# Layer with two gated linear recurrent mixers and a gated feed-forward

A Trainium2 kernel in Tile, and a series of changes to it. Each change is traced through the code, then its result is given.

The kernel keeps a 512 by 1024 activation on chip and passes it through two recurrent mixers in four chunks of 128 tokens, a merge, an output projection and a gated feed-forward network. Most weights arrive by DMA in `wload`, are split by ScalarE and VectorE into a high and a low part, and TensorE forms each of their products as three matmuls into PSUM. Working tiles rotate by tag: `dct` has nine slots, `hct` seven and `out` one, while PSUM gives three banks to `mm`, three to `dps` and two to `hps`. Five decay tiles, `early_e`, are computed ahead of time in `hct` and consumed later by the level loop of `hg_attn(0)`, and some projections are staged through DRAM (`early_q`, `early_g`, `early_b`). Dependencies between tile accesses order the engines, and a slot passes on only when every access to its earlier tile has finished.

## The inputs

The reference program's inputs, by name, type and shape:

~~~text
x: float32 [1, 512, 1024]
hg_lower_bounds: float32 [1, 512]
pre_mix_w: float32 [1, 1024]
w_in: float32 [1, 1024, 6152]
hg_norm_w: float32 [1, 128]
conv_w: float32 [1, 4, 1536]
dn_a_log: float32 [1, 4]
dn_dt_bias: float32 [1, 4]
dn_norm_w: float32 [1, 128]
w_o_hg: float32 [1, 512, 1024]
w_o_dn: float32 [1, 512, 1024]
w_out: float32 [1, 1024, 1024]
post_mix_w: float32 [1, 1024]
pre_ffn_w: float32 [1, 1024]
w_gate_up: float32 [1, 1024, 5632]
w_down: float32 [1, 2816, 1024]
post_ffn_w: float32 [1, 1024]
~~~

## The kernel

This version passes the check below. Parts that the changes do not touch are left out, as marked.

~~~python
import math
from contextlib import ExitStack, nullcontext
import numpy as np
import concourse.bass as bass
import concourse.tile as tile
from concourse import mybir
F32 = mybir.dt.float32
F32R = mybir.dt.float32r
BF16 = mybir.dt.bfloat16
U32 = mybir.dt.uint32
AF = mybir.ActivationFunctionType
ALU = mybir.AluOpType
P = 128
S = 512
D = 1024
KD = D // P
NC_ = S // P
NH = 4
DFF = 2816
NF = DFF // P
EPS = 1e-6
NEG = -30000.0
HG_LEVELS = (64, 32, 16, 8, 4, 2, 1)
HG_MASKS = (16, 8, 4, 2, 1)
OFF = dict(hg_q=0, hg_f=512, hg_i=1024, hg_g=1536, dn_q=2048, dn_k=2560, dn_v=3072,
           dn_g=3584, dn_ab=4096, m_a=4104, m_b=5128)
ORDER = ["dn_k", "dn_q", "hg_f", "dn_v", "hg_q", "dn_g", "hg_g", "m_b0", "m_b1", "m_a0", "m_a1"]
def _cols(name):
    if name in ("m_a0", "m_b0"):
        return OFF[name[:3]]
    if name in ("m_a1", "m_b1"):
        return OFF[name[:3]] + 512
    return OFF[name]
class K:
    def __init__(self, ctx, nc, tc, I, out):
        self.nc, self.tc, self.I, self.out = nc, tc, I, out
        e = ctx.enter_context
        self.cp = e(tc.tile_pool(name="cp", bufs=1))
        self.wp = e(tc.tile_pool(name="wp", bufs=1))
        self.bp = e(tc.tile_pool(name="bp", bufs=1))
        self.tp = e(tc.tile_pool(name="tp", bufs=1))
        self.dp = e(tc.tile_pool(name="dp", bufs=1, space=bass.MemoryType.DRAM))
        self.ps = e(tc.tile_pool(name="ps", bufs=1, space=bass.MemoryType.PSUM))
        self.n = self.ncol = self.nraw = 0
        self.log = {}
    def name(self, s):
        self.n += 1
        return f"{s}_{self.n}"
    def slot(self, i, shape, dt=F32):
        return self.bp.tile(shape, dt, tag=f"s{i}", name=self.name(f"s{i}"), bufs=1)
    def dct(self, shape=(P, NH, P), dt=F32):
        return self.tp.tile(list(shape), dt, tag="dct", name=self.name("dct"), bufs=9)
    def hct(self, shape=(P, NH, P), dt=F32):
        return self.tp.tile(list(shape), dt, tag="hct", name=self.name("hct"), bufs=7)
    def spill(self):
        return self.tp.tile([P, 512], F32, tag="out", name=self.name("out"), bufs=1)
    def st(self):
        return self.tp.tile([P, NH, P], F32, tag="st", name=self.name("st"), bufs=3)
    def sm(self, shape, bufs=1):
        nm = self.name("sm")
        return self.cp.tile(shape, F32, tag=nm, name=nm, bufs=1)
    def col(self):
        if self.ncol % 16 == 0:
            self.cols = self.sm([P, 16])
        self.ncol += 1
        return self.cols[:, (self.ncol - 1) % 16:(self.ncol - 1) % 16 + 1]
    def bank(self, tag, bufs, shape):
        return self.ps.tile(list(shape), F32, tag=tag, name=self.name(tag), bufs=bufs)
    def mm_ps(self, shape=(P, 512)):
        return self.bank("mm", 3, shape)
    def dps(self, shape=(P, NH, P)):
        return self.bank("dps", 3, shape)
    def hps(self, shape=(P, NH, P)):
        return self.bank("hps", 2, shape)
    def wload(self, src, shape):
        nc = self.nc
        n = shape[1] * shape[2]
        with self.tc.high_priority():
            raw = self.wp.tile([P, 1040], F32, tag="raw", name=self.name("raw"), bufs=2)
            hi = self.wp.tile([P, 1040], F32R, tag="whi", name=self.name("whi"), bufs=3)
            lo = self.wp.tile([P, 1040], F32R, tag="wlo", name=self.name("wlo"), bufs=3)
            nc.sync.dma_start(out=raw[:, :n], in_=src)
            nc.scalar.copy(hi[:, :n], raw[:, :n])
            nc.vector.tensor_tensor(out=lo[:, :n], in0=raw[:, :n], in1=hi[:, :n].bitcast(F32),
                                    op=ALU.subtract)
        r = lambda t: t[:, :n].rearrange("p (a b) -> p a b", a=shape[1])
        return r(hi), r(lo)
    def mm3(self, ps, lh, ll, rh, rl, start, stop):
        mm = self.nc.tensor.matmul
        return [mm(ps, lh, rh, start=start, stop=False), mm(ps, lh, rl, start=False, stop=False),
                mm(ps, ll, rh, start=False, stop=stop)]
    def split(self, hi, lo, src, eng=None):
        self.nc.scalar.copy(hi, src)
        self.tt(lo, src, hi.bitcast(F32), ALU.subtract, eng)
    def dense_in(self, name, evac, x=None, fts=range(4)):
        xh, xl = x or (self.xhi, self.xlo)
        for ft in fts:
            wh, wl = self.wload(self.I["w_in_a"][ORDER.index(name) * 4 + ft], (P, KD, P))
            ps = self.mm_ps()
            for k in range(KD):
                for m in self.mm3(ps, wh[:, k, :], wl[:, k, :], xh[k // 4][:, k % 4, :], xl[k // 4][:, k % 4, :],
                                  k == 0, k == KD - 1):
                    self.log.setdefault(name, []).append(m)
            with self.tc.high_priority():
                evac(ft, ps)
        return m
    def sigmoid(self, out, in_, tmp=None):
        a = self.nc.scalar.activation
        t = tmp if tmp is not None else out
        a(t, in_, AF.Exp, scale=-1.0)
        a(t, t, AF.Ln, bias=self.one)
        a(out, t, AF.Exp, scale=-1.0)
    def tt(self, out, a, b, op, eng=None):
        (eng or self.nc.vector).tensor_tensor(out=out, in0=a, in1=b, op=op)
    def stt(self, out, a, s, b, op0, op1):
        self.nc.vector.scalar_tensor_tensor(out=out, in0=a, scalar=s, in1=b, op0=op0, op1=op1)
    def consts(self):
        nc, I = self.nc, self.I
        nc.scalar.preload_act_table_set("natural_log_exp_and_others")
        self.onesr = self.cp.tile([P, P], F32R, name="onesr")
        self.first = nc.vector.memset(self.onesr.bitcast(F32), 1.0)
        self.one = self.cp.tile([P, 1], F32, name="one")
        nc.vector.memset(self.one, 1.0)
        self.eps = self.cp.tile([P, 1], F32, name="eps")
        nc.vector.memset(self.eps, EPS)
        self.lnqs = self.cp.tile([P, 1], F32, name="lnqs")
        nc.vector.memset(self.lnqs, -0.5 * math.log(128.0))
        self.pmw = self.cp.tile([P, KD], F32, name="pmw")
        nc.gpsimd.dma_start(out=self.pmw, in_=I["pre_mix_w"])
        ncm = 3 + len(HG_MASKS)
        self.cm = self.cp.tile([P, ncm, P], F32, name="cm")
        self.ident, self.triu, self.negm = (self.cm[:, i, :] for i in range(3))
        self.hgm = {h: self.cm[:, 3 + i, :] for i, h in enumerate(HG_MASKS)}
        self.cw = self.cp.tile([P, 12, 4], F32, name="cw")
        self.hnw = self.cp.tile([P, 1], F32, name="hnw")
        self.dnw = self.cp.tile([P, 1], F32, name="dnw")
        self.albc = self.cp.tile([P, 2, 4], F32, name="albc")
        self.lbraw = self.cp.tile([P, 4], F32, name="lbraw")
    def load_consts(self):
        nc, I = self.nc, self.I
        nc.sync.dma_start(out=self.cm[:, 1:], in_=I["cmat"][:, 1:])
        nc.gpsimd.dma_start(out=self.cw, in_=I["conv_w"])
        nc.gpsimd.dma_start(out=self.hnw, in_=I["hg_norm_w"])
        nc.gpsimd.dma_start(out=self.dnw, in_=I["dn_norm_w"])
        nc.gpsimd.dma_start(out=self.lbraw, in_=I["hg_lower_bounds"])
        nc.gpsimd.dma_start(out=self.albc[:, 0, :], in_=I["dn_a_log"].partition_broadcast(P))
        nc.gpsimd.dma_start(out=self.albc[:, 1, :], in_=I["dn_dt_bias"].partition_broadcast(P))
    def start(self):
        nc, I = self.nc, self.I
        V, A = nc.vector, nc.scalar
# ... lines 151 to 158 left out
        for k in range(KD):
# ... lines 160 to 162 left out
            if k % 2 == 0:
                raw, hi, lo = (self.wp.tile([P, 1040], F32 if t == "raw" else F32R, tag=t, name=self.name(t), bufs=n)
# ... lines 165 to 180 left out
        for c in range(NC_):
            junk = self.dct((P, 1024), BF16)
            A.activation(junk, xt[c // 2][:, c % 2, :], AF.Square, accum_out=self.ssq[:, c:c + 1])
        self.load_consts()
# ... lines 185 to 188 left out
        pa = [self.mm_ps() for _ in range(2)]
        pb = [self.hps((P, 512)) for _ in range(2)] + [self.dps((P, 512)) for _ in range(2)]
        for k in range(KD):
            wh, wl = ws[k]
# ... lines 193 to 208 left out
        for c in range(NC_):
            rb = self.dct((P, P))
            self.lastv = V.tensor_copy(rb, self.rstd[:, c:c + 1].to_broadcast([P, P]))
            nc.tensor.matmul(rp[:, c * P:c * P + P], rb, self.ident, start=True, stop=True)
        self.rbc = self.dct((P, 512))
        self.lasta = A.copy(self.rbc, rp)
        self.xr, self.u = xr, (uhi, ulo)
    def normalise(self):
        self.xhi = [self.slot(i, [P, 4, S], F32R) for i in range(2)]
        self.xlo = [self.slot(2 + i, [P, 4, S], F32R) for i in range(2)]
        for k in range(KD):
            g, j = k // 4, k % 4
            x, h, pw = self.xr[g][:, j, :], self.xhi[g][:, j, :], self.pmw[:, k:k + 1]
            self.tt(x, x, self.rbc, ALU.mult, self.nc.gpsimd)
            self.nc.scalar.activation(h, x, AF.Copy, scale=pw)
            self.stt(self.xlo[g][:, j, :], x, pw, h.bitcast(F32), ALU.mult, ALU.subtract)
    def small_hg(self):
        nc = self.nc
        V, A = nc.vector, nc.scalar
# ... lines 228 to 246 left out
    def gates(self):
        nc = self.nc
        V, A = nc.vector, nc.scalar
# ... lines 250 to 277 left out
        gd = self.dp.tile([16 * P], F32, name="gd")
# ... lines 279 to 281 left out
    def gates_late(self):
        V, A = self.nc.vector, self.nc.scalar
        self.gl = self.sm([P, NC_, 4])
        V.tensor_copy(self.gl, self.gb[:, :, :, P - 1])
        self.egl = self.sm([P, NC_, 4])
        A.activation(self.egl, self.gl, AF.Exp)
        self.kdw = self.sm([P, NC_, 4])
        self.tt(self.kdw, self.gl, self.Gm.rearrange("p (c h) -> p c h", c=NC_), ALU.subtract)
        A.activation(self.kdw, self.kdw, AF.Exp)
    def conv_evac(self, y, base, scale=None):
        def f(h, ps):
            if scale is not None:
                t = self.dct((P, 512))
                self.tt(t, ps, scale, ALU.mult)
                ps = t
            w = lambda j: self.cw[:, base + h, j:j + 1]
            self.nc.scalar.activation(y[:, h, :], ps, AF.Copy, scale=w(3))
            for s in (1, 2, 3):
                self.stt(y[:, h, s:], ps[:, :S - s], w(3 - s), y[:, h, s:], ALU.mult, ALU.add)
        return f
    def silu(self, y):
        for h in range(0, NH, 2):
            t = self.dct((P, 512)), self.dct((P, 512))
            for i in range(2):
                self.sigmoid(t[i], y[:, h + i, :])
                self.tt(y[:, h + i, :], y[:, h + i, :], t[i], ALU.mult)
    def colsum(self, sq, ct, ps, n=512, after=None):
        hi, lo = ct((P, n), F32R), ct((P, n), F32R)
        self.split(hi, lo, sq)
        ps = ps((P, n))
        with self.tc.issue_after(after.ins) if after else nullcontext():
            self.nc.tensor.matmul(ps, self.onesr, hi, start=True, stop=False)
            self.nc.tensor.matmul(ps, self.onesr, lo, start=False, stop=True)
        return ps
    def l2(self, y, qscale, after):
        nc = self.nc
        A = nc.scalar
        for h in range(NH):
            t = self.dct((P, 512))
            A.activation(t, y[:, h, :], AF.Square)
            ps = self.colsum(t, self.dct, self.dps, after=after[h])
            A.activation(t, ps, AF.Ln, bias=self.eps)
            e = A.activation(t, t, AF.Exp, scale=-0.5, bias=self.lnqs) if qscale else \
                A.activation(t, t, AF.Exp, scale=-0.5)
            m = nc.vector.tensor_tensor(out=y[:, h, :], in0=y[:, h, :], in1=t, op=ALU.mult)
        return e, m
    def dn_scratch(self):
        nc = self.nc
        z = self.dct((P, P))
        with self.tc.issue_after(self.gdma.ins):
            nc.gpsimd.memset(z, 0.0)
        t3 = [self.dp.tile([NC_ * NH, P + 1, P], F32, name=f"scr{i}") for i in range(3)]
        self.full = [t[:, :P, :].rearrange("h j i -> j h i") for t in t3]
        self.blk = lambda i, d, m, n, s=1: bass.AP(t3[i].tensor, t3[i].offset + d,
                                                   [[32 * P + 32, 4 * NC_ * NH], [s * P, m], [1, n]])
        nc.gpsimd.dma_start(out=self.full[2], in_=z.unsqueeze(1).to_broadcast([P, NC_ * NH, P]))
    def dn_decay(self, c):
        lm = self.dct()
        gmb = self.Gm[:, c * 4:c * 4 + 4].unsqueeze(2).to_broadcast([P, NH, P])
        self.tt(lm, self.gb[:, c], gmb, ALU.subtract)
        self.stt(lm, lm, 0.0, self.negm.unsqueeze(1).to_broadcast([P, NH, P]), ALU.min, ALU.add)
        self.nc.scalar.activation(lm, lm, AF.Exp)
        return lm
# ... lines 345 to 359 left out
    def dn_kk(self, c):
        nc = self.nc
        cs = slice(c * P, c * P + P)
        lm = self.dn_decay(c)
        ps = self.dps()
        for h in range(NH):
            nc.tensor.matmul(ps[:, h, :], self.kT[:, h, cs], self.kT[:, h, cs], start=True, stop=True)
        self.tt(self.B[:, c], ps, lm, ALU.mult)
    def dn_sub(self, Bb, R, tmp):
        nc = self.nc
        V = nc.vector
# ... lines 371 to 386 left out
    def dn_inv(self, between):
        nc = self.nc
        A, T = nc.scalar, nc.tensor
        CS = range(NC_)
        B, U = ([x[:, c] for c in CS] for x in (self.B, self.U))
# ... lines 392 to 395 left out
        def products(*lst):
            with now(), self.tc.issue_after(next(between).ins):
                for o, l, r in lst:
                    T.matmul(o, l, r, start=True, stop=True)
# ... lines 400 to 406 left out
        for c in CS:
            ps = self.dps()
            P1.append(self.dct())
            for L, H in halves:
                products(*((ps[H, h, :32], B[c][L, h, H], Tm[c][L, h, L]) for h in range(NH)))
# ... lines 412 to 420 left out
        for c in CS:
            ps = self.dps()
            with now(), self.tc.issue_after(next(between).ins):
                for h in range(NH):
                    T.transpose(ps[:64, h, :64], U[c][:64, h, :64], self.ident[:64, :64])
            Tm[c] = self.dct()
            with now():
                A.copy(Tm[c][:64, :, :64], ps[:64, :, :64])
        H = slice(64, P)
        L = slice(0, 64)
        P1 = []
        for c in CS:
            ps = self.dps()
            products(*((ps[H, h, L], B[c][L, h, H], Tm[c][L, h, L]) for h in range(NH)))
            P1.append(self.dct())
            with now():
                A.copy(P1[c][H, :, L], ps[H, :, L])
# ... lines 438 to 442 left out
    def dn_prep(self, c):
        nc = self.nc
        A, T = nc.scalar, nc.tensor
# ... lines 446 to 459 left out
    def dn_step(self, c):
        nc = self.nc
        V, A, T = nc.vector, nc.scalar, nc.tensor
# ... lines 463 to 469 left out
        Y = self.dct()
        A.copy(Y, ps)
        ps = self.dps()
        for h in range(NH):
            T.matmul(ps[:, h, :], self.U[:, c, h, :], Y[:, h, :], start=True, stop=True)
        w = self.dct()
        A.copy(w, ps)
        o = self.dps()
# ... lines 478 to 482 left out
        if c < NC_ - 1:
            ps = self.dps()
            for h in range(NH):
                T.matmul(ps[:, h, :], self.gb[:, c, h, :], w[:, h, :], start=True, stop=True)
            Sn = self.st()
            if c:
                for h in range(NH):
                    self.stt(Sn[:, h, :], self.Sd[:, h, :], self.egl[:, c, h:h + 1], ps[:, h, :],
                             ALU.mult, ALU.add)
            else:
                V.tensor_copy(Sn, ps)
            self.Sd = Sn
        return self.head_norm(c, o, self.gdn, self.odn, self.dct, self.dps)
    def head_norm(self, c, o, gate, dst, ct, ps):
        nc = self.nc
        A = nc.scalar
        cs = slice(c * P, c * P + P)
        r = ct((P, 512))
        A.activation(r, o.rearrange("p h t -> p (h t)"), AF.Square)
        og = ct()
        self.tt(og, o, gate[:, :, cs], ALU.mult)
        yield
        sp = self.colsum(r, ct, ps)
        A.activation(r, sp, AF.Ln, scale=1.0 / P, bias=self.eps)
        A.activation(r, r, AF.Exp, scale=-0.5)
        self.tt(og, og, r.rearrange("p (h t) -> p h t", h=NH), ALU.mult)
        hi, lo = dst
        self.split(hi[:, :, cs], lo[:, :, cs], og)
    def hg_prep(self):
        nc = self.nc
        V, A = nc.vector, nc.scalar
        f = self.hf
        self.hk = self.slot(13, [P, NC_, NH, P])
        for c in range(NC_):
            fc, kc = f[:, c], self.hk[:, c]
            e = self.hct()
            A.activation(e, fc, AF.Abs)
            A.activation(e, e, AF.Exp, scale=-1.0)
            A.activation(e, e, AF.Ln, bias=self.one)
            self.stt(kc, fc, 0.0, e, ALU.max, ALU.add)
            self.stt(fc, fc, 0.0, e, ALU.min, ALU.subtract)
            z = self.hct()
            for h in range(NH):
                A.activation(kc[:, h, :], kc[:, h, :], AF.Exp, scale=-1.0, bias=self.ln1m[:, h:h + 1])
                A.activation(z[:, h, :], fc[:, h, :], AF.Abs, bias=self.dAB[:, h:h + 1])
                V.tensor_scalar(out=fc[:, h, :], in0=fc[:, h, :], scalar1=self.ln1m[:, h:h + 1],
                                scalar2=self.lnlb[:, h:h + 1], op0=ALU.add, op1=ALU.max)
            A.activation(z, z, AF.Exp, scale=-1.0)
            A.activation(z, z, AF.Ln, bias=self.one)
            self.tt(z, z, fc, ALU.add)
            for h in range(NH):
                V.tensor_tensor_scan(out=fc[:, h, :], data0=self.onesr.bitcast(F32), data1=z[:, h, :], initial=0.0,
                                     op0=ALU.mult, op1=ALU.add)
    def hg_decay(self, c, lev):
        v = lambda x: x.rearrange("p h (n two t) -> p (h n) two t", two=2, t=lev)
        n = NH * P // (2 * lev)
        E = self.hct()
        Ev, bv, kv = v(E), v(self.hf[:, c]), v(self.hk[:, c])
        ref = bv[:, :, 0, lev - 1:lev].to_broadcast([P, n, lev])
        self.tt(Ev[:, :, 1, :], bv[:, :, 1, :], ref, ALU.subtract, self.nc.gpsimd)
        self.tt(Ev[:, :, 0, :], ref, bv[:, :, 0, :], ALU.subtract, self.nc.gpsimd)
        self.nc.scalar.activation(E, E, AF.Exp)
        self.tt(Ev[:, :, 0, :], Ev[:, :, 0, :], kv[:, :, 0, :], ALU.mult)
        return E
    def hg_attn(self, c, out, decays={}):
        nc = self.nc
        V, A, T = nc.vector, nc.scalar, nc.tensor
        b, k, q = self.hf[:, c], self.hk[:, c], self.hq[:, c]
        AT = self.hct()
        out.append(AT)
        pr = self.dct()
        self.tt(pr, k, q, ALU.mult, nc.gpsimd)
        ps = self.colsum(pr.rearrange("p h t -> p (h t)"), self.dct, self.hps)
        self.tt(AT, ps.rearrange("p (h t) -> p h t", h=NH), self.ident.unsqueeze(1).to_broadcast([P, NH, P]), ALU.mult)
        v = lambda x: x.rearrange("p h (n two) -> p h n two", two=2)
        bv, qv, kv, av = v(b), v(q), v(k), v(AT)
        E = self.dct((P, NH, 64))
        self.tt(E, bv[:, :, :, 1], bv[:, :, :, 0], ALU.subtract, nc.gpsimd)
        A.activation(E, E, AF.Exp)
        self.tt(E, E, qv[:, :, :, 1], ALU.mult)
        self.tt(E, E, kv[:, :, :, 0], ALU.mult)
        ps = self.colsum(E.rearrange("p h n -> p (h n)"), self.dct, self.hps, 256)
        V.copy_predicated(av[:, :, :, 1], self.hgm[1].rearrange("p (n two) -> p n two", two=2)[:, :, 1].bitcast(U32)
                          .unsqueeze(1).to_broadcast([P, NH, 64]), ps.rearrange("p (h n) -> p h n", h=NH))
        yield
        for lev in HG_LEVELS[:-1]:
            v = lambda x: x.rearrange("p h (n two t) -> p (h n) two t", two=2, t=lev)
            E = decays[lev] if lev in decays else self.hg_decay(c, lev)
            Ev, qv = v(E), v(q)
            self.tt(Ev[:, :, 1, :], Ev[:, :, 1, :], qv[:, :, 1, :], ALU.mult)
            ps = self.hps()
            if lev >= 32:
                for i in range(0, P, 2 * lev):
                    for h in range(NH):
                        T.matmul(ps[i:i + lev, h, :lev], E[:, h, i:i + lev], E[:, h, i + lev:i + 2 * lev],
                                 start=True, stop=True)
                    A.copy(AT[i:i + lev, :, i + lev:i + 2 * lev], ps[i:i + lev, :, :lev])
                yield
                continue
            for h in range(NH):
                T.matmul(ps[:, h, :], E[:, h, :], E[:, h, :], start=True, stop=True)
            V.copy_predicated(AT, self.hgm[lev].bitcast(U32).unsqueeze(1).to_broadcast([P, NH, P]), ps)
            yield
    def hg_step(self, c, AT):
        nc = self.nc
        V, A, T = nc.vector, nc.scalar, nc.tensor
        b, k, q = self.hf[:, c], self.hk[:, c], self.hq[:, c]
        vv = lambda h: self.vhg[:, c, h * P:h * P + P]
        o = self.dps()
        for h in range(NH):
            T.matmul(o[:, h, :], vv(h), AT[:, h, :], start=(h == 0), stop=(c == 0), skip_group_check=True)
        if c < NC_ - 1:
            kd = self.dct()
            self.tt(kd, b[:, :, P - 1:P].to_broadcast([P, NH, P]), b, ALU.subtract, nc.gpsimd)
            A.activation(kd, kd, AF.Exp)
            self.tt(kd, kd, k, ALU.mult)
            ps = self.dps()
            for h in range(NH):
                T.transpose(ps[:, h, :], kd[:, h, :], self.ident)
            kt = self.dct()
            A.copy(kt, ps)
            ps = self.dps()
            for h in range(NH):
                T.matmul(ps[:, h, :], kt[:, h, :], vv(h), start=True, stop=True)
        A.activation(b, b, AF.Exp)
        if c:
            self.tt(q, q, b, ALU.mult)
            for h in range(NH):
                T.matmul(o[:, h, :], self.Sh[:, h, :], q[:, h, :], start=False, stop=True, skip_group_check=True)
        if c < NC_ - 1:
            Sn = self.st()
            if c:
                for h in range(NH):
                    self.stt(Sn[:, h, :], self.Sh[:, h, :], b[:, h, P - 1:P], ps[:, h, :],
                             ALU.mult, ALU.add)
            else:
                V.tensor_copy(Sn, ps)
            self.Sh = Sn
        return self.head_norm(c, o, self.ghg, self.ohg, self.dct, self.dps)
    def gate_evac(self, g, w):
        def f(h, ps):
            t = g[:, h, :]
            self.sigmoid(t, ps)
            self.stt(t, ps, w, t, ALU.mult, ALU.mult)
        return f
    def mixers(self):
        nc = self.nc
        V, A = nc.vector, nc.scalar
        cm = lambda t: (lambda h, ps: A.copy(t[:, :, h, :], ps.rearrange("p (c t) -> p c t", c=NC_)))
        run = lambda g: [None for _ in g]
        self.kT = self.slot(11, [P, NH, S])
        self.dense_in("dn_k", self.conv_evac(self.kT, 4, self.rbc), self.u)
        self.normalise()
        with self.tc.issue_after(self.lasta.ins), self.tc.issue_after(self.lastv.ins):
            self.gates()
            self.small_hg()
        self.dn_scratch()
        self.silu(self.kT)
        self.hf = self.slot(6, [P, NC_, NH, P])
        self.dense_in("hg_f", cm(self.hf), fts=range(2))
        norm = self.l2(self.kT, False, [self.log["hg_f"][i] for i in (30, 34, 38, 42)])
        self.dn_early()
        self.dense_in("hg_f", cm(self.hf), fts=range(2, 4))
        with self.tc.issue_after(norm[0].ins), self.tc.issue_after(norm[1].ins):
            self.gates_late()
        self.qT = self.slot(12, [P, NH, S])
        self.dense_in("dn_q", self.conv_evac(self.qT, 0))
        self.silu(self.qT)
        self.vT = self.slot(7, [P, NH, S])
        self.dense_in("dn_v", self.conv_evac(self.vT, 8))
        self.gdn = self.slot(5, [P, NH, S])
        self.dense_in("dn_g", self.gate_evac(self.gdn, self.dnw))
        self.l2(self.qT, True, [self.log["dn_g"][i] for i in (6, 18, 30, 42)])
        early_q, early_g, early_b = (self.dp.tile([n, P, S], F32, name=f"early_{t}") for n, t in ((4, "q"), (2, "g"), (4, "b")))
        def qe(i, ps):
            t = self.spill()
            A.copy(t, ps)
            nc.gpsimd.dma_start(out=early_q[i], in_=t)
        def gge(i, ps):
            t = self.spill()
            self.sigmoid(t, ps)
            self.stt(t, ps, self.hnw, t, ALU.mult, ALU.mult)
            nc.gpsimd.dma_start(out=early_g[i], in_=t)
        self.hg_prep()
        self.silu(self.vT)
        self.dense_in("hg_q", qe)
        self.dense_in("hg_g", gge, fts=range(2))
        self.dn_inv((self.log["hg_q"] + self.log["hg_g"])[43::3])
        early_e = {lev: self.hg_decay(0, lev) for lev in HG_LEVELS[:5]}
        for c in range(NC_):
            self.dn_prep(c)
        self.odn = [self.slot(14 + i, [P, NH, S], F32R) for i in range(2)]
        prev = None
        for c in range(NC_):
            n = self.dn_step(c)
            next(n)
            if prev:
                run(prev)
            prev = n
        run(prev)
        def gate_out(ft, ps):
            t = self.spill()
            self.sigmoid(t, ps)
            nc.gpsimd.dma_start(out=early_b[ft], in_=t)
        self.dense_in("m_b0", gate_out)
        self.hq = self.slot(11, [P, NC_, NH, P])
        self.ghg = self.slot(12, [P, NH, S])
        for c in range(NC_):
            nc.gpsimd.dma_start(out=self.hq[:, c], in_=early_q[:, :, c * P:c * P + P].rearrange("f p t -> p f t"))
        nc.gpsimd.dma_start(out=self.ghg[:, :2], in_=early_g.rearrange("f p t -> p f t"))
        at = []
        run(self.hg_attn(0, at, early_e))
        self.dense_in("hg_g", self.gate_evac(self.ghg, self.hnw), fts=range(2, 4))
        self.ohg = [self.slot(7 + i, [P, NH, S], F32R) for i in range(2)]
        for c in range(NC_):
            nxt = self.hg_attn(c + 1, at) if c + 1 < NC_ else iter(())
            for _ in range(3):
                next(nxt, None)
            n = self.hg_step(c, at[c])
            next(n)
            run(nxt)
            run(n)
        self.mb = [self.slot(9 + i, [P, NH, S]) for i in range(2)]
        nc.gpsimd.dma_start(out=self.mb[0], in_=early_b.rearrange("f p t -> p f t"))
        def y_dn(ft, ps):
            y = self.mb[ft // 4][:, ft % 4, :]
            if ft < 4:
                self.tt(y, ps, y, ALU.mult)
            else:
                A.copy(y, ps)
        self.y_proj(0, self.odn, y_dn)
        def gate_b(ft, ps):
            self.sigmoid(ps, ps)
            y = self.mb[1][:, ft, :]
            self.tt(y, ps, y, ALU.mult)
        self.dense_in("m_b1", gate_b)
        self.ma = [self.slot((6, 13)[i], [P, NH, S]) for i in range(2)]
        for i in range(2):
            self.dense_in(f"m_a{i}", lambda ft, ps: self.sigmoid(self.ma[i][:, ft, :], ps))
    def y_proj(self, m, o, evac):
        for ch in range(4):
            wh, wl = self.wload(self.I["w_o"][m, ch], (P, 4, 256))
            for f2 in range(2):
                sl = slice(f2 * P, f2 * P + P)
                ps = self.mm_ps()
                for k in range(4):
                    self.mm3(ps, wh[:, k, sl], wl[:, k, sl], o[0][:, k, :], o[1][:, k, :], k == 0, k == 3)
                evac(ch * 2 + f2, ps)
    def y_hg(self, ft, ps):
        t = self.ma[ft // 4][:, ft % 4, :]
        self.tt(t, ps, t, ALU.mult)
        self.tt(t, t, self.mb[ft // 4][:, ft % 4, :], ALU.add)
        self.split(self.mhi[ft // 4][:, ft % 4, :], self.mlo[ft // 4][:, ft % 4, :], t)
    def merge(self):
        self.mhi = [self.slot(i, [P, 4, S], F32R) for i in range(2)]
        self.mlo = [self.slot(2 + i, [P, 4, S], F32R) for i in range(2)]
        self.y_proj(1, self.ohg, self.y_hg)
    def rstd_of(self, parts, n):
        A = self.nc.scalar
        r, bias = self.col(), self.eps
        if len(parts) == 2:
            bias = self.col()
            self.nc.vector.tensor_scalar(out=bias, in0=parts[0], scalar1=1.0 / n, scalar2=EPS, op0=ALU.mult, op1=ALU.add)
        A.activation(r, parts[-1], AF.Ln, scale=1.0 / n, bias=bias)
        A.activation(r, r, AF.Exp, scale=-0.5)
        return r
    def out_proj(self):
        nc = self.nc
        A, T = nc.scalar, nc.tensor
        pmw, pfw = [], []
        for nh in range(2):
            for lst, tile_, nm in ((pmw, self.hct, "post_mix_w"), (pfw, self.st, "pre_ffn_w")):
                t = tile_()
                lst.append(t.rearrange("p h t -> p (h t)"))
                nc.gpsimd.dma_start(out=lst[nh], in_=self.I[nm][nh * 512:nh * 512 + 512].partition_broadcast(P))
        W = []
        for i in range(8):
# ... lines 760 to 768 left out
            for j in range(2):
                raw = self.dct((P, 512))
                nc.sync.dma_start(out=raw, in_=self.I["w_out"][i, :, j * 512:j * 512 + 512])
                self.split(h_[:, j, :], l_[:, j, :], raw, nc.gpsimd if i % 2 else None)
# ... lines 773 to 776 left out
        def mms(c, ps, nh, ks):
            ts = slice(c * P, c * P + P)
            for k in ks:
                wh, wl = (w[:, k % 2, :] for w in W[nh * 4 + k // 2])
                mh, ml = self.mhi[k // 4][:, k % 4, ts], self.mlo[k // 4][:, k % 4, ts]
                T.matmul(ps, mh, wh, start=k == 0, stop=False)
                T.matmul(ps, mh, wl, start=False, stop=False)
                T.matmul(ps, ml, wh, start=False, stop=k == KD - 1)
        def post(c, v):
            ts = slice(c * P, c * P + P)
            for nh in range(2):
                ps = self.dps()
                for j in range(4):
                    T.transpose(ps[:, j, :], v[nh][:, j * P:j * P + P], self.ident)
                self.split(self.vhi[nh][:, :, ts], self.vlo[nh][:, :, ts], ps)
        vs = []
        for c in range(NC_):
            h = [self.dct((P, 512)) for _ in range(2)]
            self.h.append(h)
            xt = [self.hct((P, 512)) for _ in range(2)]
            v = [self.hct((P, 512)) for _ in range(2)]
            vs.append(v)
            sq = [self.col() for _ in range(2)]
# ... lines 800 to 822 left out
    def operand(self, src):
        if self.half is None:
            self.half = [self.wp.tile([P, 1040], F32R, tag=t, name=self.name(t), bufs=3) for t in ("whi", "wlo")]
            o = [t[:, :512] for t in self.half]
        else:
            o = [t[:, 512:1024] for t in self.half]
            self.half = None
        self.split(o[0], o[1], src)
        return o
    def block_sums(self, A, tmp, dst):
        hi, lo = A
        H, L = slice(256, 512), slice(0, 256)
# ... lines 835 to 837 left out
        S_ = [([], []) for _ in range(4)]
        for j in (slice(0, 2), slice(2, 4)):
            def block(i, t, eng=None):
                a = tmp()
                self.tt(a, hi[i][:, j, t].bitcast(F32), lo[i][:, j, t].bitcast(F32), ALU.add, eng)
                return a
            def put(i, src):
                d = dst(i, j)
                self.split(d[0], d[1], src)
                for o, x in zip(S_[i], d):
                    o += [x[:, 0], x[:, 1]]
# ... lines 849 to 861 left out
    def winograd(self, raw, A, c12, c21, c22):
        nc = self.nc
        with self.tc.high_priority(offset=200):
            B11, _, B22, B21 = (raw[:, i] for i in range(4))
            t13, t24 = (self.wp.tile([P, 1040], F32, tag="raw", name=self.name("raw"), bufs=2)[:, :1024]
# ... lines 867 to 870 left out
            W = [[t.rearrange("p (k f) -> p k f", k=4) for t in self.operand(x)]
                 for x in (B11, t13[:, 0], t24[:, 0], B21, t13[:, 1], B22, t24[:, 1])]
        X, Wb, Y = (f((P, 256)) for f in (self.mm_ps, self.dps, self.hps))
        prod = lambda i, a, ps, start: self.product(i, W[i], A[a], ps, start)
        s1, s15, s16 = (self.ftmp() for _ in range(3))
        now = self.tc.high_priority
        def first():
            prod(0, "A11", X, True)
            with now():
                nc.scalar.copy(s1, X)
            prod(1, "S1", Wb, True)
            with now():
                self.tt(s15, Wb, s1, ALU.add)
        def second():
            prod(2, "S2", Y, True)
            with now():
                self.tt(s16, Y, s1, ALU.add)
            prod(3, "A12", X, False)
            prod(4, "S3", Y, False)
            with now():
                self.tt(c22, Y, s15, ALU.add)
            prod(5, "S4", Wb, False)
            with now():
                self.tt(c12, Wb, s16, ALU.add)
        def third():
            prod(6, "A22", Y, False)
            with now():
                self.tt(c21, Y, s1, ALU.add)
        return X, first, second, third
    def product(self, i, W, A, ps, start):
        wh, wl = W
        ah, al = A
        mm = self.nc.tensor.matmul
        for k in range(4):
            mm(ps, wh[:, k, :], ah[k], start=start and k == 0, stop=False, skip_group_check=True)
            mm(ps, wh[:, k, :], al[k], start=False, stop=False, skip_group_check=True)
            mm(ps, wl[:, k, :], ah[k], start=False, stop=k == 3, skip_group_check=True)
    def ftmp(self):
        if self.fhalf is None:
            self.fhalf = self.hct((P, 512))
            return self.fhalf[:, :256]
        t, self.fhalf = self.fhalf[:, 256:], None
        return t
    def ffn(self):
        nc = self.nc
        A = nc.scalar
        self.half = self.fhalf = None
        gt = []
        def gslot(i):
            if i % 4 == 0:
                gt.append(self.slot((4, 13, 11, 12, 14, 15)[i // 4], [P, 4, S]))
            return gt[i // 4][:, i % 4, :]
        def mms(ps, w, ts):
            for k in range(KD):
                self.mm3(ps[:, ts], w[0][:, k, :], w[1][:, k, :], self.vhi[k // 4][:, k % 4, ts],
                         self.vlo[k // 4][:, k % 4, ts], k == 0, k == KD - 1)
        load = lambda ft, gu: self.wload(self.I["w_gu"][ft, gu], (P, KD, P))
        def evac(t, g, u):
            with self.tc.high_priority():
                self.sigmoid(t, g)
                self.tt(t, t, g, ALU.mult)
                self.tt(t, t, u, ALU.mult)
        bank = lambda gu: self.hps((P, 512)) if gu else self.mm_ps()
        first = [(0, 0), (0, 1), (1, 0)]
        ws = {p: load(*p) for p in first}
# ... lines 936 to 942 left out
        L = self.block_sums((self.vhi, self.vlo), lambda: next(sp), lambda i, j: (so[i][:, 0, j], so[i][:, 1, j]))
# ... lines 944 to 958 left out
        for ft in range(NF):
# ... lines 960 to 968 left out
            with self.tc.high_priority():
                raw = self.slot(5 + ft % 2, [P, 4, 512])
                for gu in range(2):
                    src = self.I["w_gu"][ft, gu].rearrange("p (a b) -> p a b", a=2)
                    nc.sync.dma_start(out=raw[:, gu], in_=src[:, 0])
                    nc.sync.dma_start(out=raw[:, 3 - gu], in_=src[:, 1])
            g, u = self.hct((P, 512)), self.hct((P, 512))
            X, p1, p2, p3 = self.winograd(raw, L, u[:, lo], g[:, hi], u[:, hi])
            p1()
# ... lines 978 to 982 left out
    def down(self):
        nc = self.nc
        A, T, g = nc.scalar, nc.tensor, nc.gpsimd
        L, H = slice(0, 256), slice(256, 512)
        KT = 4
        now = self.tc.high_priority
        def left(k, half):
            with self.tc.high_priority():
                t = self.hct((P, 2, 256), F32R)
                self.split(t[:, 0], t[:, 1], self.gt[k // 4][:, k % 4, half * 256:half * 256 + 256])
            return t
        def prod(ps, a, w, c, st, sp, n=slice(0, 512), off=0):
            ts = slice(c % 2 * P, c % 2 * P + P)
            gh, gl = a[:, 0, ts], a[:, 1, ts]
            cols = slice(off + n.start, off + n.stop)
            T.matmul(ps[:, n], gh, w[0][:, cols], start=st, stop=False, skip_group_check=True)
            T.matmul(ps[:, n], gh, w[1][:, cols], start=False, stop=False, skip_group_check=True)
            T.matmul(ps[:, n], gl, w[0][:, cols], start=False, stop=sp, skip_group_check=True)
        def load(k):
            return [x[:, 0] for x in self.wload(self.I["w_down"][k], (P, 1, D))]
# ... lines 1003 to 1009 left out
        def square(src, acc):
            A.activation(self.dct((P, 512))[:, :src.shape[-1]], src, AF.Square, accum_out=acc)
        def residual(o, r, h, pool=False):
            if pool:
                A.activation(o, o, AF.Copy, scale=r)
                self.tt(o, o, h, ALU.add, g)
            else:
                self.stt(o, o, r, h, ALU.mult, ALU.add)
        def finish(c, ps):
            for nh in range(2):
                square(ps[nh], sq[c][nh])
                self.tt(fc(c, nh), ps[nh], w1[nh], ALU.mult)
            r = self.rstd_of(sq[c], D)
            for nh in range(2):
                residual(fc(c, nh), r, self.h[c][nh])
                nc.sync.dma_start(out=self.out[c, :, nh * 512:nh * 512 + 512], in_=fc(c, nh))
        ps = {(c, nh): self.dps((P, 512)) if c * 2 + nh < 3 else self.mm_ps() for c in range(2) for nh in range(2)}
        for k in range(NF):
            w, a = load(k), left(k, 0)
            for c in range(2):
                for nh in range(2):
                    prod(ps[c, nh], a, w, c, k == 0, k == NF - 1, off=nh * 512)
        ps.update({(c, nh): self.mm_ps() if c == 2 else self.hps((P, 512)) for c in (2, 3) for nh in range(2)})
        held = [[self.slot(i, [P, 2, D], F32R) for i in js] for js in ((8, 9), (10, 0))]
        late = []
        for k in range(NF):
# ... lines 1036 to 1038 left out
            else:
                i = k - NF + KT
                with now():
                    raw = self.wp.tile([P, 1040], F32, tag="raw", name=self.name("raw"), bufs=2)[:, :D]
# ... lines 1043 to 1062 left out
        Z = [self.mm_ps() for _ in range(2)]
# ... lines 1064 to 1080 left out
    def run(self):
        for f in (self.consts, self.start, self.mixers, self.merge, self.out_proj, self.ffn, self.down):
            f()
# ... lines 1084 to 1118 left out
def kernel(**inputs):
    import concourse.bacc as _bacc
    import concourse.tile as _tile
    from concourse.bass_utils import run_bass_kernel_spmd as _run
    nc = _bacc.Bacc("TRN2", target_bir_lowering=False, num_devices=1)
    arrays, I = {}, {}
    for n, a in layouts(inputs).items():
        arrays[f"in_{n}_dram"] = a
        I[n] = nc.dram_tensor(f"in_{n}_dram", a.shape, mybir.dt.from_np(a.dtype), kind="ExternalInput").ap()
    out = nc.dram_tensor("out_0_dram", (1, S, D), F32, kind="ExternalOutput").ap()
# ... lines 1129 to 1134 left out
~~~

## The check

Each version is built for the chip and then run in the instruction-level simulator with its race detector on. The run must end, and the outputs must be finite and agree with the reference within bounds. A version can fail by a data race (a PSUM bank conflict among them), a semaphore race, a deadlock, NaN or inf, wrong values, a read of memory that it has not written, or a refusal by the build. The simulator fills memory that was never written with NaN and refuses most reads of bytes that still belong to an earlier tile. Tile gives a tile its slot at its first write; tiles of one tag take their slots in the order in which the code first writes them, while other ready work may be reordered; a deadlock over slots is found when the kernel is built.

## Change 1, to the kernel above

~~~diff
--- before.py
+++ after.py
@@ -52,8 +52,6 @@
         return self.tp.tile(list(shape), dt, tag="dct", name=self.name("dct"), bufs=9)
     def hct(self, shape=(P, NH, P), dt=F32):
         return self.tp.tile(list(shape), dt, tag="hct", name=self.name("hct"), bufs=7)
-    def spill(self):
-        return self.tp.tile([P, 512], F32, tag="out", name=self.name("out"), bufs=1)
     def st(self):
         return self.tp.tile([P, NH, P], F32, tag="st", name=self.name("st"), bufs=3)
     def sm(self, shape, bufs=1):
@@ -550,18 +548,18 @@
         b, k, q = self.hf[:, c], self.hk[:, c], self.hq[:, c]
         AT = self.hct()
         out.append(AT)
-        pr = self.dct()
+        pr = self.hct()
         self.tt(pr, k, q, ALU.mult, nc.gpsimd)
-        ps = self.colsum(pr.rearrange("p h t -> p (h t)"), self.dct, self.hps)
+        ps = self.colsum(pr.rearrange("p h t -> p (h t)"), self.hct, self.hps)
         self.tt(AT, ps.rearrange("p (h t) -> p h t", h=NH), self.ident.unsqueeze(1).to_broadcast([P, NH, P]), ALU.mult)
         v = lambda x: x.rearrange("p h (n two) -> p h n two", two=2)
         bv, qv, kv, av = v(b), v(q), v(k), v(AT)
-        E = self.dct((P, NH, 64))
+        E = self.hct((P, NH, 64))
         self.tt(E, bv[:, :, :, 1], bv[:, :, :, 0], ALU.subtract, nc.gpsimd)
         A.activation(E, E, AF.Exp)
         self.tt(E, E, qv[:, :, :, 1], ALU.mult)
         self.tt(E, E, kv[:, :, :, 0], ALU.mult)
-        ps = self.colsum(E.rearrange("p h n -> p (h n)"), self.dct, self.hps, 256)
+        ps = self.colsum(E.rearrange("p h n -> p (h n)"), self.hct, self.hps, 256)
         V.copy_predicated(av[:, :, :, 1], self.hgm[1].rearrange("p (n two) -> p n two", two=2)[:, :, 1].bitcast(U32)
                           .unsqueeze(1).to_broadcast([P, NH, 64]), ps.rearrange("p (h n) -> p h n", h=NH))
         yield
@@ -655,11 +653,11 @@
         self.l2(self.qT, True, [self.log["dn_g"][i] for i in (6, 18, 30, 42)])
         early_q, early_g, early_b = (self.dp.tile([n, P, S], F32, name=f"early_{t}") for n, t in ((4, "q"), (2, "g"), (4, "b")))
         def qe(i, ps):
-            t = self.spill()
+            t = self.hct((P, 512))
             A.copy(t, ps)
             nc.gpsimd.dma_start(out=early_q[i], in_=t)
         def gge(i, ps):
-            t = self.spill()
+            t = self.hct((P, 512))
             self.sigmoid(t, ps)
             self.stt(t, ps, self.hnw, t, ALU.mult, ALU.mult)
             nc.gpsimd.dma_start(out=early_g[i], in_=t)
@@ -681,7 +679,7 @@
             prev = n
         run(prev)
         def gate_out(ft, ps):
-            t = self.spill()
+            t = self.hct((P, 512))
             self.sigmoid(t, ps)
             nc.gpsimd.dma_start(out=early_b[ft], in_=t)
         self.dense_in("m_b0", gate_out)
~~~

The change removes `spill` and its `out` buffer and takes the staging tiles of `qe`, `gge` and `gate_out`, plus `pr`, `E` and both `colsum` splits in `hg_attn`, from `hct`. Two things are to be checked: whether each `gate_out` tile gets an `hct` slot while `early_e` is live, and whether `pr`, `hi` and `lo` of the first `colsum` can all be written before any `early_e` tile is released.

`gate_out` runs in `self.dense_in("m_b0", gate_out)`, after `early_e` has taken five of the seven `hct` slots. Each of its four tiles is written by `self.sigmoid(t, ps)` and last read by the store into `early_b[ft]`. Neither step needs a later `hct` tile, so the four rotate through two slots and this place holds.

In `hg_attn(0)`, `AT` is requested first but written only after the first `colsum`. The write order of the tag is therefore `pr`, `hi`, `lo`, `AT`, `E`. `pr` and `hi` take slots six and seven, and `lo` needs an eighth. The subtraction in `split` that writes `lo` reads both, so neither is released before it.

An `early_e` tile is released only after its level matmuls. Those write `hps` tiles, which come behind the `hps` tiles of both `colsum` calls. The second `colsum` starts its `hps` tile from its own `hi`, an `hct` tile queued behind `lo`. Every release thus waits for `lo`, and `lo` waits for a release: a deadlock.

Verdict: it deadlocks.

Result: the version deadlocked.

~~~text
DeadlockException: Deadlock detected!
Tile hct_376_2428 (needed by I-2430, InstTensorTensor from kernel.py::112) is waiting for a slot of tag 'hct' of pool 'tp' (bufs=7); all of that tag's slots are held by hct_286_1979, hct_287_1984, hct_288_1989, hct_289_1994, hct_290_1999, hct_374_2425, hct_375_2427.
Tile s6_539_3317 (needed by I-3350, InstActivation from kernel.py::108) is waiting for a slot of tag 's6' of pool 'bp' (bufs=1); all of that tag's slots are held by s6_92_672.
Tile mm_556_3427 (needed by I-3428, InstMatmult from kernel.py::88) is waiting for a slot of tag 'mm' of pool 'ps' (bufs=3); all of that tag's slots are held by mm_544_3325, mm_548_3359, mm_552_3393.
[cut]
~~~

## Change 2, to the kernel above

~~~diff
--- before.py
+++ after.py
@@ -550,18 +550,18 @@
         b, k, q = self.hf[:, c], self.hk[:, c], self.hq[:, c]
         AT = self.hct()
         out.append(AT)
-        pr = self.dct()
+        pr = self.hct()
         self.tt(pr, k, q, ALU.mult, nc.gpsimd)
-        ps = self.colsum(pr.rearrange("p h t -> p (h t)"), self.dct, self.hps)
+        ps = self.colsum(pr.rearrange("p h t -> p (h t)"), self.hct, self.hps)
         self.tt(AT, ps.rearrange("p (h t) -> p h t", h=NH), self.ident.unsqueeze(1).to_broadcast([P, NH, P]), ALU.mult)
         v = lambda x: x.rearrange("p h (n two) -> p h n two", two=2)
         bv, qv, kv, av = v(b), v(q), v(k), v(AT)
-        E = self.dct((P, NH, 64))
+        E = self.hct((P, NH, 64))
         self.tt(E, bv[:, :, :, 1], bv[:, :, :, 0], ALU.subtract, nc.gpsimd)
         A.activation(E, E, AF.Exp)
         self.tt(E, E, qv[:, :, :, 1], ALU.mult)
         self.tt(E, E, kv[:, :, :, 0], ALU.mult)
-        ps = self.colsum(E.rearrange("p h n -> p (h n)"), self.dct, self.hps, 256)
+        ps = self.colsum(E.rearrange("p h n -> p (h n)"), self.hct, self.hps, 256)
         V.copy_predicated(av[:, :, :, 1], self.hgm[1].rearrange("p (n two) -> p n two", two=2)[:, :, 1].bitcast(U32)
                           .unsqueeze(1).to_broadcast([P, NH, 64]), ps.rearrange("p (h n) -> p h n", h=NH))
         yield
@@ -655,11 +655,11 @@
         self.l2(self.qT, True, [self.log["dn_g"][i] for i in (6, 18, 30, 42)])
         early_q, early_g, early_b = (self.dp.tile([n, P, S], F32, name=f"early_{t}") for n, t in ((4, "q"), (2, "g"), (4, "b")))
         def qe(i, ps):
-            t = self.spill()
+            t = self.hct((P, 512))
             A.copy(t, ps)
             nc.gpsimd.dma_start(out=early_q[i], in_=t)
         def gge(i, ps):
-            t = self.spill()
+            t = self.hct((P, 512))
             self.sigmoid(t, ps)
             self.stt(t, ps, self.hnw, t, ALU.mult, ALU.mult)
             nc.gpsimd.dma_start(out=early_g[i], in_=t)
@@ -681,7 +681,7 @@
             prev = n
         run(prev)
         def gate_out(ft, ps):
-            t = self.spill()
+            t = self.hct((P, 512))
             self.sigmoid(t, ps)
             nc.gpsimd.dma_start(out=early_b[ft], in_=t)
         self.dense_in("m_b0", gate_out)
~~~

The change moves `pr`, `E` and both `colsum` splits of `hg_attn`, and the staging tiles of `qe`, `gge` and `gate_out`, to `hct`, leaving `spill` defined but unused. Two things are to be checked: whether the seven `hct` slots cover `early_e` together with `pr`, `hi` and `lo` in `hg_attn(0)`, and whether the `qe` and `gge` tiles free their slots for the `early_e` tiles written after them.

`early_e` holds one `hct` tile for each of `HG_LEVELS[:5]`, and once they are computed only the level loop of `hg_attn(0)` reads them, so two of seven slots are open before that loop. The first `hct` writes of `hg_attn(0)` are `pr`, then `hi` and `lo` of the first `colsum`; `AT` follows them. `pr` and `hi` fill the tag. `self.tt(lo, src, hi.bitcast(F32), ALU.subtract, eng)` reads both, so both stay until `lo`, the eighth tile, is written.

Nor can level 64 give up its tile. Its matmuls write the third `hps` tile of `hg_attn(0)`, behind those of the two `colsum` calls. The second of these begins with a matmul on the second `hi`, which follows `lo`, `AT` and `E` in the `hct` order. `lo` waits for a slot that only work behind `lo` returns.

The four `qe` and two `gge` tiles precede `early_e`. Each ends with its store to `early_q` or `early_g` and needs no later `hct` tile, so that place holds. The circle at `lo` deadlocks the build.

Verdict: it deadlocks.

Result: the version deadlocked.

~~~text
DeadlockException: Deadlock detected!
Tile hct_376_2428 (needed by I-2430, InstTensorTensor from kernel.py::114) is waiting for a slot of tag 'hct' of pool 'tp' (bufs=7); all of that tag's slots are held by hct_286_1979, hct_287_1984, hct_288_1989, hct_289_1994, hct_290_1999, hct_374_2425, hct_375_2427.
Tile s6_539_3317 (needed by I-3350, InstActivation from kernel.py::110) is waiting for a slot of tag 's6' of pool 'bp' (bufs=1); all of that tag's slots are held by s6_92_672.
Tile mm_556_3427 (needed by I-3428, InstMatmult from kernel.py::90) is waiting for a slot of tag 'mm' of pool 'ps' (bufs=3); all of that tag's slots are held by mm_544_3325, mm_548_3359, mm_552_3393.
[cut]
~~~

## Change 3, to the kernel above

~~~diff
--- before.py
+++ after.py
@@ -52,8 +52,6 @@
         return self.tp.tile(list(shape), dt, tag="dct", name=self.name("dct"), bufs=9)
     def hct(self, shape=(P, NH, P), dt=F32):
         return self.tp.tile(list(shape), dt, tag="hct", name=self.name("hct"), bufs=7)
-    def spill(self):
-        return self.tp.tile([P, 512], F32, tag="out", name=self.name("out"), bufs=1)
     def st(self):
         return self.tp.tile([P, NH, P], F32, tag="st", name=self.name("st"), bufs=3)
     def sm(self, shape, bufs=1):
@@ -556,12 +554,12 @@
         self.tt(AT, ps.rearrange("p (h t) -> p h t", h=NH), self.ident.unsqueeze(1).to_broadcast([P, NH, P]), ALU.mult)
         v = lambda x: x.rearrange("p h (n two) -> p h n two", two=2)
         bv, qv, kv, av = v(b), v(q), v(k), v(AT)
-        E = self.dct((P, NH, 64))
+        E = self.hct((P, NH, 64))
         self.tt(E, bv[:, :, :, 1], bv[:, :, :, 0], ALU.subtract, nc.gpsimd)
         A.activation(E, E, AF.Exp)
         self.tt(E, E, qv[:, :, :, 1], ALU.mult)
         self.tt(E, E, kv[:, :, :, 0], ALU.mult)
-        ps = self.colsum(E.rearrange("p h n -> p (h n)"), self.dct, self.hps, 256)
+        ps = self.colsum(E.rearrange("p h n -> p (h n)"), self.hct, self.hps, 256)
         V.copy_predicated(av[:, :, :, 1], self.hgm[1].rearrange("p (n two) -> p n two", two=2)[:, :, 1].bitcast(U32)
                           .unsqueeze(1).to_broadcast([P, NH, 64]), ps.rearrange("p (h n) -> p h n", h=NH))
         yield
@@ -655,11 +653,11 @@
         self.l2(self.qT, True, [self.log["dn_g"][i] for i in (6, 18, 30, 42)])
         early_q, early_g, early_b = (self.dp.tile([n, P, S], F32, name=f"early_{t}") for n, t in ((4, "q"), (2, "g"), (4, "b")))
         def qe(i, ps):
-            t = self.spill()
+            t = self.hct((P, 512))
             A.copy(t, ps)
             nc.gpsimd.dma_start(out=early_q[i], in_=t)
         def gge(i, ps):
-            t = self.spill()
+            t = self.hct((P, 512))
             self.sigmoid(t, ps)
             self.stt(t, ps, self.hnw, t, ALU.mult, ALU.mult)
             nc.gpsimd.dma_start(out=early_g[i], in_=t)
@@ -681,7 +679,7 @@
             prev = n
         run(prev)
         def gate_out(ft, ps):
-            t = self.spill()
+            t = self.hct((P, 512))
             self.sigmoid(t, ps)
             nc.gpsimd.dma_start(out=early_b[ft], in_=t)
         self.dense_in("m_b0", gate_out)
~~~

The change drops `spill`, stages `qe`, `gge` and `gate_out` in `hct`, and moves `E` and the second `colsum` split of `hg_attn` there, while `pr` and the first split stay in `dct`. Two things are to be checked: whether `hi` of the second `colsum` finds an `hct` slot beside `early_e`, `AT` and `E`, and whether every staging tile keeps its slot until its store has read it.

With `pr` and the first split in `dct`, the first `hct` write of `hg_attn(0)` is `AT`, from the first `colsum` result times `self.ident`. `early_e` holds five slots, `AT` the sixth and `E` the seventh. `hi` of the second `colsum` is the eighth tile. `nc.scalar.copy(hi, src)` reads `E`, and so does the subtraction after it, so `E` stays until `hi` and `lo` exist. `AT` stays until the matmuls of `hg_step(0)`.

The remaining slots belong to `early_e`, whose last readers are the level matmuls. Level 64 writes the third `hps` tile of `hg_attn(0)`, after the second `colsum` has first written its own. That first write is the matmul of `self.onesr` with the waiting `hi`. So `hi` waits for a slot, the slot for level 64, level 64 for the second `hps` tile, and that tile for `hi`.

The staging tiles play no part. A tile's release waits for every access to it, the store included, so each keeps its slot until it has been read. The build ends in a deadlock over `hct`.

Verdict: it deadlocks.

Result: the version deadlocked.

~~~text
DeadlockException: Deadlock detected!
Tile hct_379_2440 (needed by I-2442, InstTensorCopy from kernel.py::91) is waiting for a slot of tag 'hct' of pool 'tp' (bufs=7); all of that tag's slots are held by hct_286_1979, hct_287_1984, hct_288_1989, hct_289_1994, hct_290_1999, hct_373_2424, hct_378_2435.
Tile s6_539_3317 (needed by I-3350, InstActivation from kernel.py::108) is waiting for a slot of tag 's6' of pool 'bp' (bufs=1); all of that tag's slots are held by s6_92_672.
Tile mm_556_3427 (needed by I-3428, InstMatmult from kernel.py::88) is waiting for a slot of tag 'mm' of pool 'ps' (bufs=3); all of that tag's slots are held by mm_544_3325, mm_548_3359, mm_552_3393.
[cut]
~~~

## Change 4, to the kernel above

~~~diff
--- before.py
+++ after.py
@@ -659,7 +659,7 @@
             A.copy(t, ps)
             nc.gpsimd.dma_start(out=early_q[i], in_=t)
         def gge(i, ps):
-            t = self.spill()
+            t = self.hct((P, 512))
             self.sigmoid(t, ps)
             self.stt(t, ps, self.hnw, t, ALU.mult, ALU.mult)
             nc.gpsimd.dma_start(out=early_g[i], in_=t)
@@ -681,7 +681,7 @@
             prev = n
         run(prev)
         def gate_out(ft, ps):
-            t = self.spill()
+            t = self.hct((P, 512))
             self.sigmoid(t, ps)
             nc.gpsimd.dma_start(out=early_b[ft], in_=t)
         self.dense_in("m_b0", gate_out)
~~~

The change takes the staging tiles of `gge` and `gate_out` from `hct` instead of `spill`, which `qe` alone still uses. Two things are to be checked: whether the `gate_out` tiles can rotate through the `hct` slots that the five `early_e` tiles leave, and whether the `gge` tiles, written between those of `hg_prep` and `early_e`, are released without waiting on a later `hct` tile.

`early_e` is written before `self.dense_in("m_b0", gate_out)` and holds five of seven `hct` slots. `gate_out` makes four tiles. Each is written by the three activations of `sigmoid` from a PSUM bank and read by one store to `early_b[ft]`. No step reads `early_e` or a later `hct` tile, so every tile ends by itself and the next takes its slot. After them `hg_attn(0)` needs `AT` as the sixth tile and the `hg_decay` tile of level 2 as the seventh, which fits even with all of `early_e` live. `pr`, `E` and both `colsum` splits are in `dct`.

`gge` makes two tiles, for `fts=range(2)`. They come after the `e` and `z` tiles of `hg_prep`, which end inside their own chunk's arithmetic. A `gge` tile is written by `sigmoid`, updated by `stt` with `self.hnw`, and stored to `early_g[i]`. These read only the `mm` bank and the constants `self.one` and `self.hnw` besides the tile. Its slot is free once the store has read it, and `early_e` follows without a circle.

Verdict: it passes the check.

Result: the version passed the check.

## Change 5, to the kernel above

~~~diff
--- before.py
+++ after.py
@@ -561,7 +561,7 @@
         A.activation(E, E, AF.Exp)
         self.tt(E, E, qv[:, :, :, 1], ALU.mult)
         self.tt(E, E, kv[:, :, :, 0], ALU.mult)
-        ps = self.colsum(E.rearrange("p h n -> p (h n)"), self.dct, self.hps, 256)
+        ps = self.colsum(E.rearrange("p h n -> p (h n)"), self.hct, self.hps, 256)
         V.copy_predicated(av[:, :, :, 1], self.hgm[1].rearrange("p (n two) -> p n two", two=2)[:, :, 1].bitcast(U32)
                           .unsqueeze(1).to_broadcast([P, NH, 64]), ps.rearrange("p (h n) -> p h n", h=NH))
         yield
~~~

The change takes `hi` and `lo` of the second `colsum` in `hg_attn` from `hct` instead of `dct`, while `E` stays in `dct`. Two things are to be checked: whether the seven `hct` slots suffice when `AT` of two chunks is live during the overlap with `hg_step`, and whether `lo` can obtain a slot in `hg_attn(0)` beside `early_e`, `AT` and `hi`.

In the overlap, `hg_step` takes its own tiles from `dct`, `dps` and `st`, and reads `at[c]`. When `hg_attn(c + 1)` writes its second split, `hct` holds `at[c]`, `at[c + 1]`, `hi` and `lo`: four of seven. The two matmuls of `colsum` end `hi` and `lo`, and each level tile written after them ends with its own matmuls. `hi` waits for `lo`, and `at[c + 1]` waits for the level tiles, but the two `AT` tiles leave five slots through which the split and the level tiles pass in turn.

In `hg_attn(0)`, `early_e`, `AT` and `hi` fill all seven slots, and `lo` is the eighth. The matmul on `hi` needs no `lo`, and it gives the second `hps` tile its bank. The first `hps` tile was freed when `AT` was written from it, so level 64 has a bank. Its multiply by `q` and its four matmuls do not depend on `lo`, and they may run ahead of it. They are the last accesses to that `early_e` tile, because `A.copy` reads `ps`. Its slot goes to `lo`.

The Trainium skill's page "PSUM — Partial Sum Buffer" confines a first matmul's clearing to its own bank, so the half-finished column sum survives.

Verdict: it passes the check.

Result: the version passed the check.

## Change 6, to the kernel above

~~~diff
--- before.py
+++ after.py
@@ -556,7 +556,7 @@
         self.tt(AT, ps.rearrange("p (h t) -> p h t", h=NH), self.ident.unsqueeze(1).to_broadcast([P, NH, P]), ALU.mult)
         v = lambda x: x.rearrange("p h (n two) -> p h n two", two=2)
         bv, qv, kv, av = v(b), v(q), v(k), v(AT)
-        E = self.dct((P, NH, 64))
+        E = self.hct((P, NH, 64))
         self.tt(E, bv[:, :, :, 1], bv[:, :, :, 0], ALU.subtract, nc.gpsimd)
         A.activation(E, E, AF.Exp)
         self.tt(E, E, qv[:, :, :, 1], ALU.mult)
~~~

The change takes the pairwise decay tile `E` in `hg_attn` from `hct` instead of `dct`, leaving both `colsum` splits in `dct`. Two things are to be checked: whether `E` finds an `hct` slot in `hg_attn(0)` beside the five `early_e` tiles and `AT`, and whether `E` is released without waiting on the `hct` tile that `hg_decay` writes next.

`E` is first written after `AT`, by the gpsimd subtraction of neighbouring columns of `b`. At that point in `hg_attn(0)` the `hct` tag holds the five `early_e` tiles, `AT` and now `E`: seven tiles in seven slots. `pr` and the splits of both `colsum` calls draw on `dct`, so no eighth `hct` tile is needed before `E` can be released.

After its exponential and two multiplies, `E` is read by `split` only: `self.nc.scalar.copy(hi, src)` and the subtraction that writes `lo`. Both outputs are `dct` tiles, and the matmuls that follow read those. `E` is therefore released as soon as `lo` is written, with no `hct` write in between. In chunk 0 the next `hct` tile is the `hg_decay` tile of level 2, because `decays` supplies the five levels before it.

In later chunks `hg_decay` writes level 64 next. `at[c]`, `at[c + 1]`, `E` and that tile make four of seven, and `E` again ends without waiting for that tile.

Verdict: it passes the check.

Result: the version passed the check.
